# A change to a kernel

A Trainium2 kernel in raw Bass. Each change is traced through the code before it is run; then its result is given, and at the end why.

## The inputs

From the reference program:

~~~python
D_MODEL = 2048
BATCH = 1
SEQ = 256
DEPTH = 2
GDN_HEADS = 16
GDN_HEAD_DIM = 128
GDN_WIDTH = GDN_HEADS * GDN_HEAD_DIM
GDN_CHUNK = 64
CONV_K = 4
CONV_CH = 3 * GDN_WIDTH
SWA_Q_HEADS = 32
SWA_KV_HEADS = 4
SWA_HEAD_DIM = 64
SWA_GROUP = SWA_Q_HEADS // SWA_KV_HEADS
SWA_WIDTH = SWA_Q_HEADS * SWA_HEAD_DIM
SWA_KV_WIDTH = SWA_KV_HEADS * SWA_HEAD_DIM
WINDOW = 128
SWA_BLOCK = 128
ROPE_THETA = 10000.0
NORM_EPS = 1e-6
L2_EPS = 1e-6
SPLIT_SIZES = (CONV_CH, GDN_HEADS, GDN_HEADS, GDN_WIDTH,
               SWA_WIDTH, SWA_KV_WIDTH, SWA_KV_WIDTH, SWA_WIDTH,
               D_MODEL, D_MODEL)
IN_COLS = CONV_CH + 2 * GDN_HEADS + GDN_WIDTH + 2 * SWA_WIDTH + 2 * SWA_KV_WIDTH + 2 * D_MODEL
DEPTH_2 = 1
GRID_W = 64
D_ATTN = D_MODEL // 2
HEAD_DIM = 128
N_ATTN_HEADS = D_ATTN // HEAD_DIM
WIN_R = 8
WIN_C = 16
D_REC = D_MODEL - D_ATTN
REC_BLOCKS = 8
REC_BLOCK_W = D_REC // REC_BLOCKS
CONV_W = 4
C_RG = 8.0
D_IN_PROJ = 3 * D_ATTN + 2 * D_REC
D_PLE = 256
def setup_inputs(seed=0):
    out = dict(first_inputs(seed))
    for name, value in second_inputs(seed + 1).items():
        if name != "x":
            out[name + "_2"] = value
    return out
def setup_inputs(seed=0):
    import zlib
    import numpy as np
    out = dict(_drawn_inputs(seed))
    spreads = {}
    factors = {'norm_w': 3.577,
     'gdn_norm_w': 4.21,
     'swa_sinks': 8.0,
     'g_mix_pre_2': 2.748,
     'rpb_2': 8.0,
     'b_rg_a_2': 60.222,
     'b_rg_i_2': 30.931,
     'g_attn_out_2': 17.029,
     'g_rec_out_2': 16.956,
     'g_mix_post_2': 3.901,
     'g_ffn_pre_2': 3.738,
     'g_ffn_post_2': 18.267,
     'g_ple_pre_2': 32.152,
     'g_ple_post_2': 25.147,
     'conv_b_2': 4.267}
    for name, (base, spread) in spreads.items():
        noise = np.random.default_rng([zlib.crc32(name.encode()), seed]).standard_normal(out[name].shape)
        drawn = base * np.exp(spread * noise) if base else spread * noise
        out[name] = __import__('jax').numpy.asarray(drawn.astype(out[name].dtype))
    for name, factor in factors.items():
        out[name] = (out[name] * factor).astype(out[name].dtype)
    return out
~~~

## The kernel

This version passes the check below. Parts that the changes do not touch are left out, as marked.

~~~python
from contextlib import ExitStack
import numpy as np
import concourse.bass as bass
from concourse import mybir
F32 = mybir.dt.float32
F32R = mybir.dt.float32r
I32 = mybir.dt.int32
ALU = mybir.AluOpType
ACT = mybir.ActivationFunctionType
AX = mybir.AxisListType
P = 128
D = 2048
KT = D // P
T = 256
LAYERS = 2
HEADS = 16
PAIRS = HEADS // 2
KV = 4
DFF = 5632
FF_GROUPS = DFF // P // 4
# ... lines 21 to 24 left out
Q_PRE, Q_GDN, Q_END, Q_SWA, Q_OUT = 2, 2 * PAIRS, 8, 2 * KV, 4
Q_LAYER = Q_PRE + Q_GDN + Q_END + Q_SWA + Q_END + Q_OUT
Q_NA, Q_RG, Q_MIX, Q_FF, Q_PLE = 6, 4, 4, 3 * FF_GROUPS, 4
Q_SECOND = LAYERS * Q_LAYER
N_Q = Q_SECOND + Q_NA + Q_RG + Q_MIX + Q_FF + Q_PLE
CONST_AT, CONST_N = {}, 0
# ... lines 31 to 36 left out
PAR_AT, PAR_N = {}, 0
# ... lines 38 to 41 left out
SEC_AT, SEC_N = {}, 0
# ... lines 43 to 47 left out
class Steps:
# ... lines 49 to 54 left out
    def start(self, who):
        self.seen[who] = []
        if who == "act":
            self.seen["dma"] = []
    def done(self, inst, who, step):
        seen = self.seen.setdefault(who, [])
        assert step not in seen, (self.stage, who, step)
        seen.append(step)
        known = self.places.setdefault(who, [])
        if step not in known:
            known.append(step)
        assert known.index(step) == len(seen) - 1, (self.stage, who, step)
        inst.then_inc(self.sems[who], 16 if who == "dma" else 1)
    def wait_runs(self, eng, who, runs):
        assert who in self.seeded, (self.stage, who)
        eng.wait_ge(self.sems[who], runs * len(self.places.get(who, [])) + 1)
    def seed(self, eng, who):
        if who in self.seeded:
            eng.sem_inc(self.sems[who], 1)
    def wait(self, eng, who, step, run=0):
        known = self.places.get(who, [])
        at = known.index(step) + 1 if step in known else 1
        unit = 16 if who == "dma" else 1
        eng.wait_ge(self.sems[who], (run * len(known) + at) * unit + (1 if who in self.seeded else 0))
def build_program(nc, places, x_t, c_t, pos, stream, ada, ple_w, ple_x, rg_w, rpb, consts, params, params2, out_t, until=None):
    ctx = ExitStack()
    with ctx:
        def sb(name, shape, dt=F32):
            return ctx.enter_context(nc.sbuf_tensor(name, shape, dt))
        def sem(name):
# ... lines 85 to 94 stand in the diff
        C = sb("C", [P, CONST_N])
        PAR = sb("PAR", [P, LAYERS, PAR_N])
        SEC = sb("SEC", [P, SEC_N])
        WS = sb("WS", [P, 7168])
        KR = sb("KR", [P, KV, T])
        VB = sb("VB", [P, 2, KV * 64])
        ROPE = sb("ROPE", [P, 2, T])
        CA = sb("CA", [P, KT])
        MOD = sb("MOD", [P, 48])
        NW = sb("NW", [P, KT])
# ... lines 105 to 107 left out
        PB = [ctx.enter_context(nc.psum_tensor(f"bank{i}", [P, 512], F32)) for i in range(8)]
        G = PB[0:2]
# ... lines 110 to 112 left out
        def const(name, a=0, b=None):
            at, n = CONST_AT[name]
            return C[:, at + a:at + (n if b is None else b)]
        def par(l, name, a=0, n=None):
            at, m = PAR_AT[name]
            return PAR[:, l, bass.ds(at + a, m if n is None else n)]
        def sec(name, a=0, n=None):
            at, m = SEC_AT[name]
            return SEC[:, bass.ds(at + a, m if n is None else n)]
        def ws(at, *shape, of=WS):
            n = int(np.prod(shape))
            v = of[:, at:at + n]
            if len(shape) == 2:
                v = v.rearrange("p (a b) -> p a b", b=shape[1])
            if len(shape) == 3:
                v = v.rearrange("p (a b c) -> p a b c", b=shape[1], c=shape[2])
            return v
# ... lines 130 to 134 left out
        lo_ready = sem("lo_ready")
        half_used = sem("half_used")
        tile_ready = sem("tile_ready")
        tile_taken = sem("tile_taken")
        const_in = sem("const_in")
        mod_ready = sem("mod_ready")
# ... lines 141 to 151 left out
        st_norm = stage("norm")
# ... lines 153 to 162 left out
        st_out = stage("out", seeded=("dve",))
        st_post, st_na, st_rgset, st_rg = stage("post"), stage("na", seeded=("pool",)), stage("rgset"), stage("rg", seeded=("pe", "dve"))
        st_gu, st_dn, st_zero, st_ple, st_gate = stage("gu", seeded=("dve",)), stage("dn", seeded=("dve",)), stage("zero"), stage("ple"), stage("gate", seeded=("dve",))
# ... lines 166 to 187 left out
        def pe_half(pe, q, sbk, k, fill, bank, xh, xl, token_major=False, between=None, tiles=None):
            out = G[bank]
            pe.wait_ge(lo_ready, q * 8 + (2 * sbk + k + 1))
            if k == 0:
                pe.wait_ge(tile_taken, fill + 1)
            s = (2 * sbk + k) % 4
            for j in range(KT // 2):
                if j == KT // 4 and between:
                    between()
                kt = k * (KT // 2) + j
                if tiles and kt % 4 == 0:
                    tiles(kt // 4)
                wh, wl = Wh[:, s, j * P:(j + 1) * P], Wl[:, s, j * P:(j + 1) * P]
                first, last = kt == 0, kt == KT - 1
                if token_major:
                    for tt in range(2):
                        o = out[:, tt * P:(tt + 1) * P]
                        ah, al = xh[:, kt, tt * P:(tt + 1) * P], xl[:, kt, tt * P:(tt + 1) * P]
                        pe.matmul(o, ah, wh, start=first and tt == 0, stop=False, skip_group_check=True)
                        pe.matmul(o, ah, wl, start=False, stop=False, skip_group_check=True)
                        mm = pe.matmul(o, al, wh, start=False, stop=last, skip_group_check=True)
                else:
                    pe.matmul(out[:, 0:T], wh, xh[:, kt, :], start=first, stop=False)
# ... lines 211 to 216 stand in the diff
            act.wait_ge(half_used, q * 8 + (n - 3))
            act.copy(Wh[:, n % 4, :], raw[:, (sbk + 2) % 4, k * (D // 2):(k + 1) * (D // 2)]).then_inc(hi_ready, 1)
        def dve_low(dve, q, sbk, k):
            n = 2 * sbk + 4 + k
            dve.wait_ge(hi_ready, q * 8 + n + 1)
            dve.tensor_tensor(Wl[:, n % 4, :], raw[:, (sbk + 2) % 4, k * (D // 2):(k + 1) * (D // 2)],
                              Wh[:, n % 4, :].bitcast(F32), ALU.subtract).then_inc(lo_ready, 1)
        def act_tile(act, q, sbk):
            act.wait_ge(half_used, q * 8 + (2 * sbk + 2))
        block = ctx.enter_context(nc.Block())
        @block.sync
        def _(sp):
# ... lines 229 to 232 left out
            sp.dma_start(Y[:, 0:1, :].bitcast(I32), pos).then_inc(const_in, 16)
            sp.dma_start(X[:], x_t).then_inc(x_in, 16)
            for s in range(4):
                sp.dma_start(raw[:, s, :], stream[s]).then_inc(landed[s], 16)
            with sp.Fori(1, N_Q if until is None else until) as q:
                for s in range(4):
                    sp.wait_ge(lo_ready, q * 8 + (2 * s - 6))
                    sp.dma_start(raw[:, s, :], stream[q * 4 + s]).then_inc(landed[s], 16)
            sp.wait_ge(x_final, 1)
            sp.dma_start(out_t, X[:]).then_inc(out_done, 16)
            sp.wait_ge(out_done, 16)
        def act_norm(act, run, src, wcol, bcol, split=False):
# ... lines 245 to 261 left out
        def dve_norm(dve, run, src, split=False):
# ... lines 263 to 273 left out
        def pe_norm(pe, run, split=False, whole=True):
# ... lines 275 to 283 left out
            if whole:
                S.wait(pe, "dve", "lo3", run)
        def normed(pe, run):
            return lambda g: st_norm.wait(pe, "dve", f"lo{g}", run)
# ... lines 288 to 296 left out
        def dve_setup(dve):
# ... lines 298 to 307 left out
            last, at = "turns", 0
            for n, part in enumerate(TWO_PI_PARTS):
                S.wait(dve, "dve", last)
                S.done(dve.scalar_tensor_tensor(rx[:, 2 + n % 2, :], rx[:, 1, :], -part, rx[:, at, :], ALU.mult, ALU.add), "dve", f"less{n}")
                last, at = f"less{n}", 2 + n % 2
# ... lines 313 to 327 left out
        def act_ada(act, l):
            st_out.wait_runs(act, "dve", l * Q_OUT)
            st_setup.wait(act, "dve", "signed_sin")
            with act.Fori(0, 2) as third:
                for kt in range(KT):
                    s = kt % 4
                    act.wait_ge(ada_used, l * 32 + third * 16 + kt + 1)
                    act.dma_start(ada_ring[s], ada[l, kt * P:(kt + 1) * P, bass.ds(third * D, D)]).then_inc(ada_in[s], 16)
        def dve_ada(dve, l):
            S = st_ada
            dve.wait_ge(const_in, 80)
            with dve.Fori(0, 2) as third:
                S.start("dve")
                for kt in range(KT):
                    s = kt % 4
                    dve.wait_ge(ada_in[s], (l * 8 + third * 4 + (kt // 4 + 1)) * 16)
                    if kt == 0:
                        i = dve.tensor_scalar(ada_acc, ada_ring[s], CA[:, 0:1], None, ALU.mult)
                    else:
                        dve.wait_ge(ada_used, l * 32 + third * 16 + kt + 4)
# ... lines 348 to 353 left out
            dve.scalar_tensor_tensor(NW[:], MOD[:, 16:32], 1.0, par(l, "norm_w"), ALU.add, ALU.mult).then_inc(mod_ready, 1)
# ... lines 355 to 365 left out
        def act_gate_slabs(act, l, j):
            for x in range(2):
                act.wait_ge(gm_used, l * GM + (j * 2 + (x + 2)))
                act.dma_start(gm_slab[x], ada[l, bass.ds(j * (2 * P) + x * P, P), 2 * D:3 * D]).then_inc(gm_in[x], 16)
        def dve_gate_slabs(dve, l, j):
            for x in range(2):
                dve.wait_ge(gm_in[x], (l * (KT // 2) + (j + 1)) * 16)
                dve.wait_ge(gm_used, l * GM + (j * 2 + (x + 3)))
                dve.scalar_tensor_tensor(gm_acc, gm_slab[x], CA[:, bass.ds(j * 2 + x, 1)], gm_acc, ALU.mult, ALU.add).then_inc(gm_used, 1)
# ... lines 375 to 380 left out
        def dve_gate(dve, l):
# ... lines 382 to 385 left out
            dve.tensor_scalar(MOD[:, 32:48], MOD[:, 32:48], 0.5, None, ALU.mult).then_inc(mod_ready, 1)
# ... lines 387 to 389 left out
        def pe_pre(pe, l):
            S = st_pre
            S.start("pe")
            for b in range(8):
                for k in range(2):
                    if b in (4, 5):
                        pe_half(pe, l * Q_LAYER + b // 4, b % 4, k, l * 184 + b, b % 2, Hh, Hl, token_major=True)
                    else:
                        pe_half(pe, l * Q_LAYER + b // 4, b % 4, k, l * 184 + b, b % 2, Hh, Hl,
                                tiles=normed(pe, l) if b == 0 else None)
                if b == 5:
                    for i in range(2):
                        pe.wait_ge(tile_taken, l * 184 + (2 * i + 4))
# ... lines 403 to 408 left out
        def act_pre(act, l):
            S = st_pre
            S.start("act")
            q = l * Q_LAYER
            for b in range(8):
                act_cast(act, q + b // 4, b % 4, 0)
                act_cast(act, q + b // 4, b % 4, 1)
                act_tile(act, q + b // 4, b % 4)
                src = G[b % 2]
                if b < 4:
                    act.copy(kx[:, b, :], src[:, 0:T]).then_inc(tile_taken, 1)
                elif b < 6:
                    act.copy(VB[:, :, (b - 4) * P:(b - 3) * P], src[:, 0:T].rearrange("p (t c) -> p t c", t=2)).then_inc(tile_taken, 1)
                elif b == 6:
                    act.activation(ba[:, 0, :], src[0:HEADS, 0:T], ACT.Identity, scale=-1.0, bias=const("zero")[0:HEADS]).then_inc(tile_taken, 1)
                else:
                    act.activation(ba[:, 1, :], src[0:HEADS, 0:T], ACT.Identity, bias=par(l, "dt")[0:HEADS]).then_inc(tile_taken, 1)
            act.wait_ge(tile_taken, l * 184 + 8 + 2)
# ... lines 427 to 429 left out
            S.done(act.activation(ba_abs, ba_abs, ACT.Exp, scale=-1.0), "act", "exp_b")
# ... lines 431 to 441 left out
        def dve_pre(dve, l):
# ... lines 443 to 445 left out
            st_norm.wait(dve, "dve", "lo3", l)
            S.done(dve.memset(cin[:, :, 0:3], 0.0), "dve", "zero")
            for b in range(8):
                dve_low(dve, q + b // 4, b % 4, 0)
                dve_low(dve, q + b // 4, b % 4, 1)
                if b == 5:
                    dve.wait_ge(tile_taken, l * 184 + 6)
# ... lines 453 to 472 left out
        LEVEL, SCAN = 5, 10
# ... lines 474 to 574 left out
        def act_gdn(act, l, i, gemm, chain):
# ... lines 576 to 580 left out
            def work(n):
                if n == 0:
                    st_cv.wait(act, "dve", "conv3_3", r)
                    S.done(act.activation(tmp[:, 0:4, :], cs[:, 0:4, :], ACT.Tanh, scale=0.5), "act", "tanh")
                    S.wait_runs(act, "dve", r)
                    S.done(act.dma_start(gb[:], rows_d[:, bass.ds(c * 2, 2), :].partition_broadcast(P)), "dma", "gb")
                    S.done(act.activation(zs, zin, ACT.Tanh, scale=0.5), "act", "tanh_z")
                    S.wait(act, "dve", "silu", r)
                    S.done(act.activation(tmp[:, 0:4, :], cs[:, 0:4, :], ACT.Square), "act", "sq")
                if n == 3:
                    S.wait(act, "pe", "ssq", r)
                    for h in range(2):
                        S.done(act.activation(tmp[:, 2 * h:2 * h + 2, :], B[h][:, :].rearrange("p (a b) -> p a b", b=T), ACT.Ln, bias=const("eps4")), "act", f"ln{h}")
                    for h in range(2):
                        S.wait(act, "act", f"ln{h}", r)
                        S.done(act.activation(tmp[:, 2 * h:2 * h + 2, :], tmp[:, 2 * h:2 * h + 2, :], ACT.Exp, scale=-0.5,
                                              bias=const("zero" if h else "lnq")), "act", f"rs{h}")
                if n == 3:
                    S.wait(act, "pool", "E2", r)
                    S.done(act.activation(E[:, :, :], E[:, :, :], ACT.Exp, scale=-1.0), "act", "decay")
                    S.wait(act, "dve", "conv5_3", r)
                    S.done(act.activation(tmp[:, 4:6, :], cs[:, 4:6, :], ACT.Tanh, scale=0.5), "act", "tanh_v")
                    S.done(act.activation(cdec, gb[:, 0, :, 63::64], ACT.Exp), "act", "cdec")
                    S.wait(act, "act", "cdec", r)
                    S.done(act.activation(gb[:, 0], gb[:, 0], ACT.Exp), "act", "exp_gc")
                if n == SCAN:
                    S.wait(act, "pe", "U", r)
                    S.done(act.copy(U[:], u4(B[0][:, :])), "act", "U")
                if n == SCAN + 4:
                    S.wait(act, "pe", "o3", r)
                    S.done(act.activation(osq, B[5][:, :].rearrange("p (a b) -> p a b", b=T), ACT.Square), "act", "osq")
                    S.done(act.copy(ot, B[5][:, :].rearrange("p (a b) -> p a b", b=T)), "act", "ot")
                if n == SCAN + 5:
                    S.wait(act, "pe", "ossq", r)
                    S.done(act.activation(osq, B[4][:, :].rearrange("p (a b) -> p a b", b=T), ACT.Ln, scale=1.0 / P, bias=const("eps")), "act", "o_ln")
                    S.wait(act, "act", "o_ln", r)
                    S.done(act.activation(osq, osq, ACT.Exp, scale=-0.5, bias=const("zero")), "act", "o_rs")
            for n in range(16):
                if chain:
                    work(n)
                if gemm:
                    b, k = n // 2, n % 2
                    act_cast(act, q + b // 4, b % 4, k)
                    if k:
# ... lines 625 to 629 left out
                        dst = zin[:, b, :] if b < 2 else cin[:, b - 2, 3:3 + T]
                        act.copy(dst, G[b % 2][:, 0:T]).then_inc(tile_taken, 1)
            if gemm:
                act.wait_ge(tile_taken, l * 184 + 8 + i * 8 + 8 + 2)
# ... lines 634 to 654 left out
        def dve_gdn(dve, l, i, gemm, chain):
# ... lines 656 to 670 left out
            def before(n):
                if n == 0:
                    S.wait(dve, "act", "tanh", r)
# ... lines 674 to 681 left out
                if LEVEL <= n < LEVEL + 5:
                    s = 2 << (n - LEVEL)
                    at = 64 * (n - LEVEL)
# ... lines 685 to 703 left out
            def after(n):
# ... lines 705 to 725 left out
                if LEVEL <= n < LEVEL + 5:
# ... lines 727 to 729 left out
                    if n < LEVEL + 4:
                        S.wait(dve, "pe", f"MZ{s}", r)
                        mm = upper(Mm, s)
# ... lines 733 to 753 left out
            def next_conv(n):
                if n == SCAN + 3:
                    st_cv.start("dve")
                if n == SCAN + 4:
                    if chain:
                        S.wait(dve, "pe", "o3", r)
                    dve.wait_ge(tile_taken, l * 184 + 8 + i * 8 + 6 + 2)
# ... lines 761 to 763 left out
            for n in range(16):
                if chain:
                    before(n)
                if gemm and (n or not chain):
                    late = 1 if chain else 0
                    dve_low(dve, q + (n - late) // 8, (n - late) // 2 % 4, (n - late) % 2)
# ... lines 770 to 773 left out
            if gemm and chain:
                dve_low(dve, q + 1, 3, 1)
# ... lines 776 to 782 stand in the diff
                if half == 0:
                    st_gdn.wait(pe, "dve", "o_lo", l * PAIRS + PAIRS - 1)
                else:
# ... lines 786 to 796 stand in the diff
                S.start("act")
                if half == 0:
                    act_gate_slabs(act, l, j)
                r, q = l * Q_END + j, l * Q_LAYER + q0 + j
                S.wait_runs(act, "dve", r)
# ... lines 802 to 812 stand in the diff
            with dve.Fori(0, Q_END) as j:
                S.start("dve")
                r, q = l * Q_END + j, l * Q_LAYER + q0 + j
# ... lines 816 to 828 stand in the diff
        Pm = [ws(4096, 2, 384), ws(4864, 2, 384)]
        qsin = ws(4096, 4, T)
# ... lines 831 to 835 left out
        def pe_swa(pe, l, g, gemm, chain):
            S, q = st_swa, l * Q_LAYER + Q_PRE + Q_GDN + Q_END + 2 * g
# ... lines 838 to 841 left out
            def before(n):
                if n == 0:
                    pe.wait_ge(tile_taken, l * 184 + 104 + c * 8 + 8 + 2)
# ... lines 845 to 883 left out
        def act_swa(act, l, g, gemm, chain):
# ... lines 885 to 889 left out
            def work(n):
                t = n // 4
                if n == 0:
                    S.done(act.activation(zsb, zx, ACT.Tanh, scale=0.5), "act", "tanh_z")
                    S.done(act.copy(kg, KR[:, bass.ds(c, 1), :].rearrange("p a b -> p (a b)")), "act", "kg")
                    S.done(act.copy(vg, VB[:, :, bass.ds(c * 64, 64)]), "act", "vg")
                if n % 4 == 2 and n < 16:
                    S.wait(act, "dve", f"negm{t}", r)
                    for h in range(2):
                        for x, (a, b) in enumerate(((0, 128), (128, 384))):
                            m = 2 * h + x
                            S.done(act.activation(Pm[t % 2][:, h, a:b], Pm[t % 2][:, h, a:b], ACT.Exp, scale=0.125,
                                                  bias=negm[:, m:m + 1], accum_out=den[:, m:m + 1]), "act", f"exp{t}_{m}")
                    S.done(act.activation(esink, esink, ACT.Exp), "act", f"esink{t}")
                if n % 4 == 0 and n:
                    t = n // 4 - 1
                    S.wait(act, "pe", f"turn{t}", r)
                    for h in range(2):
                        x = act.copy(PT[:, h, :], B[2 + h][:, 0:384])
                    S.done(x, "act", f"PT{t}")
                if n % 4 == 2 and n > 2:
                    t = n // 4 - 1
                    S.wait(act, "dve", f"o{t}", r)
                    S.done(act.copy(Oh[:, bass.ds(c * 4 + t, 1), :].rearrange("p a b -> p (a b)"), of), "act", f"hi{t}")
            for n in range(16):
                if chain:
                    work(n)
                if gemm:
                    b, k = n // 2, n % 2
                    act_cast(act, q + b // 4, b % 4, k)
                    if k:
                        if chain and b == 0:
                            S.wait(act, "dve", "rot", r)
                        act_tile(act, q + b // 4, b % 4)
                        dst = zx[:, b, :] if b < 4 else qx[:, b - 4, :]
                        act.copy(dst, G[b % 2][:, 0:T]).then_inc(tile_taken, 1)
            if gemm:
                act.wait_ge(tile_taken, l * 184 + 104 + g * 8 + 8 + 2)
            if chain:
                work(16)
                work(18)
        def dve_swa(dve, l, g, gemm, chain):
            S, q = st_swa, l * Q_LAYER + Q_PRE + Q_GDN + Q_END + 2 * g
# ... lines 933 to 936 left out
            def before(n):
                t = n // 4
                if n == 0:
                    dve.wait_ge(tile_taken, l * 184 + 104 + c * 8 + 8 + 2)
# ... lines 941 to 975 left out
                if n % 4 == 2 and n > 2:
# ... lines 977 to 983 left out
                    at = bass.ds(c * 4 + t, 1)
# ... lines 985 to 991 left out
            if gemm and chain:
                dve_low(dve, q + 1, 3, 1)
            if chain:
                before(18)
        def act_out(act, l):
            S = st_y
            S.start("act")
            S_end = st_end[1]
            S_end.wait(act, "dve", "y", l * Q_END + Q_END - 1)
# ... lines 1001 to 1015 stand in the diff
            for g in range(4):
                S.wait(dve, "act", f"hi{g}", l)
# ... lines 1018 to 1032 stand in the diff
            with pe.Fori(0, Q_OUT) as j:
# ... lines 1034 to 1040 stand in the diff
            for g in range(4):
                S.wait(pe, "act", f"sq{g}", run)
                for j in range(4 * g, 4 * g + 4):
                    i = pe.matmul(B[0][:, 0:T], ones, sq_of[:, j, :], start=j == 0, stop=j == KT - 1)
            S.done(i, "pe", "sum")
        def act_post(act, run, src):
# ... lines 1047 to 1076 left out
        Q2, F2 = Q_SECOND, LAYERS * 184
        def pe_na(pe, i):
            S = st_na
            S.start("pe")
            for h in range(5):
                x = (h - 1) % 2
                if h:
                    pe.wait_ge(tile_taken, i * 12 + (F2 + 3 * h + 2))
# ... lines 1085 to 1105 left out
        def act_na(act, i):
            S = st_na
            S.start("act")
            for h in range(5):
                x = (h - 1) % 2
                for n in range(6):
# ... lines 1112 to 1126 left out
                    if h and n == 5:
                        S.wait(act, "pe", f"pv{h - 1}", i)
                        S.done(act.copy(Y[:, bass.ds(i * 4 + (h - 1), 1), :].rearrange("p a b -> p (a b)"), B[3][:, 0:T]), "act", f"o{h - 1}")
                    if h < 4:
# ... lines 1131 to 1133 left out
                        if k:
                            if h >= 2 and n == 1:
                                S.wait(act, "pe", f"score{h - 2}", i)
                            if h >= 2 and n == 5:
                                S.wait(act, "pe", f"pv{h - 2}", i)
                            act_tile(act, q, b % 4)
                            src = G[b % 2][:, 0:T]
                            if n == 5:
                                act.copy(vh[h % 2], src.rearrange("p (t c) -> p t c", t=2)).then_inc(tile_taken, 1)
                            else:
                                act.copy((qh, kh)[n // 2][h % 2], src).then_inc(tile_taken, 1)
        def pool_na(pool, i):
# ... lines 1146 to 1191 left out
        def dve_rgset(dve):
# ... lines 1193 to 1200 left out
            at = SEC_AT["b_a"][0]
# ... lines 1202 to 1222 left out
        def act_rg(act, i, gemm, chain):
# ... lines 1224 to 1227 left out
            for b in range(4):
                if chain and b == 0:
                    S.wait_runs(act, "pe", r)
                    S.done(act.dma_start(rgw, rg_w[:, bass.ds(r * 2, 2), :]), "dma", "rgw")
                    act.wait_ge(tile_taken, r * 4 + (F_R + 4 + 2))
# ... lines 1233 to 1255 left out
                if gemm:
# ... lines 1257 to 1259 left out
                    dst = yin[:, b // 2, :] if b % 2 else xin[:, b // 2, 2:2 + T]
                    act.copy(dst, G[b % 2][:, 0:T]).then_inc(tile_taken, 1)
        def dve_rg(dve, i, gemm, chain):
# ... lines 1263 to 1266 left out
            for b in range(4):
                if chain and b == 0:
                    S.wait_runs(dve, "dve", r)
                    dve.wait_ge(tile_taken, r * 4 + (F_R + 4 + 2))
# ... lines 1271 to 1298 left out
                if chain and b == 3:
# ... lines 1300 to 1307 left out
                        S.done(dve.tensor_tensor_scan(hh[:, 2 * m + 1, ::-1], aa[:, 2 * m + 1, ::-1], gi_t[:, 2 * m + 1, ::-1], 0.0, ALU.mult, ALU.add), "dve", f"bwd{m}")
                    S.wait(dve, "dve", "bwd1", r)
# ... lines 1310 to 1333 stand in the diff
        Q_F, F_F = Q_M + Q_MIX, F_M + 16
        Q_P, F_P = Q_F + Q_FF, F_F + 16 * FF_GROUPS
        fg, ft, fu = ws(0, 4, T), ws(1024, 4, T), ws(2048, 4, T)
        fd = [ws(3072, 2, T), ws(3584, 2, T)]
        fo = ws(4096, 4, T)
# ... lines 1339 to 1345 stand in the diff
            S.start("act")
            S.wait_runs(act, "dve", run)
# ... lines 1348 to 1360 stand in the diff
            S.done(act.copy(Oh[:, 4 * par_:4 * par_ + 4, :], fo), "act", "hi")
        def dve_gu(dve, q, f, run):
            st_gu.start("dve")
# ... lines 1364 to 1372 stand in the diff
            S.wait(dve, "act", "hi", run)
            S.done(dve.tensor_tensor(Ol[:, 4 * par_:4 * par_ + 4, :], fo, Oh[:, 4 * par_:4 * par_ + 4, :].bitcast(F32), ALU.subtract), "dve", "lo")
        def pe_dn(pe, q, f, run, par_, hidden):
            st_gu.wait(pe, "dve", "lo", run)
            for b in range(4):
                for k in range(2):
                    pe.wait_ge(lo_ready, q * 8 + (2 * b + k + 1))
                    pe.wait_ge(tile_taken, f + (2 * b + k + 1))
                    s = (2 * b + k) % 4
                    for t in range(2):
                        for x in range(4):
                            at = (t * 4 + x) * P
                            o = G[k][:, t * T:(t + 1) * T]
                            wh, wl = Wh[:, s, at:at + P], Wl[:, s, at:at + P]
# ... lines 1387 to 1390 left out
                    m.then_inc(half_used, 1)
        def act_dn(act, q, f, run, par_, hidden):
            S = st_dn
            S.start("act")
            for b in range(4):
                for k in range(2):
                    act_cast(act, q, b, k)
                    h = 2 * b + k
                    if h < 2:
                        S.wait_runs(act, "dve", run)
                    else:
                        S.wait(act, "dve", f"y{h - 2}", run)
                    act.wait_ge(half_used, q * 8 + (h + 1))
                    act.copy(fd[k], G[k][:, :].rearrange("p (a b) -> p a b", b=T)).then_inc(tile_taken, 1)
                if b == 1 and hidden:
                    act_hidden(act, *hidden)
        def dve_dn(dve, q, f, run, par_, hidden):
            S = st_dn
            S.start("dve")
            for b in range(4):
                for k in range(2):
                    dve_low(dve, q, b, k)
                    h = 2 * b + k
                    dve.wait_ge(tile_taken, f + (h + 1 + 2))
# ... lines 1415 to 1429 left out
        plw, px, pg = ws(0, KT, 2 * P), ws(4096, 2, T), ws(4608, 4, T)
# ... lines 1431 to 1440 left out
        def act_ple(act):
            S = st_ple
            S.start("act")
            st_norm.wait(act, "pe", "sum", 5)
            S.done(act.dma_start(plw, ple_w), "dma", "ple_w")
            S.done(act.dma_start(px, ple_x), "dma", "ple_x")
# ... lines 1447 to 1456 stand in the diff
            with pe.Fori(0, 2) as i:
                pe_na(pe, i)
            pe_rg(pe, 0, True, False)
            with pe.Fori(1, Q_RG) as i:
# ... lines 1461 to 1474 stand in the diff
            act_post(act, 0, X)
            st_post.wait(act, "dve", "x3", 0)
            act_norm(act, 2, X, sec("mix_pre"), None)
            with act.Fori(0, 2) as i:
# ... lines 1479 to 1482 left out
            with act.Fori(1, Q_RG) as i:
                act_rg(act, i, True, True)
            act_rg(act, Q_RG, False, True)
# ... lines 1486 to 1496 stand in the diff
            act_norm(act, 4, X, sec("ffn_pre"), None)
            st_norm.wait(act, "dve", "lo3", 4)
            feed_forward(act, act_gu, act_hidden, act_dn)
            st_dn.wait(act, "dve", "y7", FF_GROUPS - 1)
            act_post(act, 2, Y)
            st_post.wait(act, "dve", "x3", 2)
# ... lines 1503 to 1514 stand in the diff
            dve_post(dve, 0, X, "final", False)
            st_post.wait(dve, "dve", "x3", 0)
            dve_norm(dve, 2, X)
            with dve.Fori(0, 2) as i:
# ... lines 1519 to 1521 left out
            with dve.Fori(1, Q_RG) as i:
                dve_rg(dve, i, True, True)
# ... lines 1524 to 1530 stand in the diff
            st_norm.wait(dve, "act", "hi3", 4)
            st_norm.wait(dve, "dve", "lo3", 4)
            st_zero.start("dve")
            st_zero.done(dve.memset(Y[:], 0.0), "dve", "zero_y")
            st_zero.wait(dve, "dve", "zero_y")
            feed_forward(dve, dve_gu, dve_hidden, dve_dn)
            st_dn.wait(dve, "dve", "y7", FF_GROUPS - 1)
            dve_post(dve, 2, Y, "ffn_post", True)
            st_post.wait(dve, "dve", "x3", 2)
# ... lines 1540 to 1552 stand in the diff
            dve.tensor_scalar(RS[0:1, 0, 0:1], RS[0:1, 0, 0:1], 1.0, None, ALU.mult).then_inc(x_final, 1)
        @block.gpsimd
        def _(pool):
            seed(pool, "pool")
            with pool.Fori(0, LAYERS) as l:
                with pool.Fori(0, PAIRS) as c:
                    pool_gdn(pool, l, c + 1)
            with pool.Fori(0, 2) as i:
# ... lines 1561 to 1582 left out
        def _(act):
            act.sem_inc(tile_taken, 2)
# ... lines 1585 to 1587 left out
            for n in range(4):
                act.wait_ge(landed[n // 2], 16)
                act.copy(Wh[:, n, :], raw[:, n // 2, (n % 2) * (D // 2):(n % 2 + 1) * (D // 2)]).then_inc(hi_ready, 1)
            with act.Fori(0, LAYERS) as l:
                act_ada(act, l)
                act.wait_ge(mod_ready, l * 2 + 1)
# ... lines 1594 to 1610 left out
        def _(dve):
            seed(dve, "dve")
            dve_setup(dve)
            for n in range(4):
                dve.wait_ge(hi_ready, n + 1)
                dve.tensor_tensor(Wl[:, n, :], raw[:, n // 2, (n % 2) * (D // 2):(n % 2 + 1) * (D // 2)], Wh[:, n, :].bitcast(F32), ALU.subtract).then_inc(lo_ready, 1)
# ... lines 1617 to 1643 left out
def constants():
    c = np.zeros((P, CONST_N), np.float32)
    def put(name, v):
        at, n = CONST_AT[name]
# ... lines 1648 to 1670 left out
    half = np.float32(32)
# ... lines 1672 to 1678 left out
def stream_of(x):
    out = []
    for l in range(LAYERS):
# ... lines 1682 to 1690 left out
        gated = [np.stack([blocks(g), blocks(np.asarray(p[l]))], 1).reshape(32, P, D) for g, p in ((ga, x["proj_a"]), (gb, x["proj_b"]))]
# ... lines 1692 to 1712 left out
def arrays_of(x):
# ... lines 1714 to 1727 left out
    at = np.arange(T)
# ... lines 1729 to 1754 left out
~~~

## The check

Each version is built for the chip and then run in the instruction-level simulator with its race detector on. The run must end, and the outputs must be finite and agree with the reference within bounds. A version can fail by a data race, a semaphore race, a deadlock, NaN or inf, wrong values, a read of memory that it has not written, or a refusal by the build. The simulator fills memory that was never written with NaN and refuses most reads of bytes that still belong to an earlier tile.

## Change 1, to the kernel above

~~~diff
--- before.py
+++ after.py
@@ -85,10 +85,9 @@
             return ctx.enter_context(nc.semaphore(name))
         X = sb("X", [P, KT, T])
         Y = sb("Y", [P, KT, T])
-        Hh = sb("Hh", [P, KT, T], F32R)
-        Hl = sb("Hl", [P, KT, T], F32R)
-        Oh = sb("Oh", [P, KT, T], F32R)
-        Ol = sb("Ol", [P, KT, T], F32R)
+        H = sb("H", [P, KT, 2, T], F32R)
+        O = sb("O", [P, KT, 2, T], F32R)
+        Hh, Hl, Oh, Ol = H[:, :, 0, :], H[:, :, 1, :], O[:, :, 0, :], O[:, :, 1, :]
         raw = sb("raw", [P, 4, D])
         Wh = sb("Wh", [P, 4, D // 2], F32R)
         Wl = sb("Wl", [P, 4, D // 2], F32R)
@@ -211,6 +210,24 @@
                     pe.matmul(out[:, 0:T], wh, xl[:, kt, :], start=False, stop=False)
                     mm = pe.matmul(out[:, 0:T], wl, xh[:, kt, :], start=False, stop=last)
             mm.then_inc(half_used, 1)
+        def pe_wide(pe, q, sbk, k, fill, bank, x, tiles=None):
+            out = G[bank]
+            pe.wait_ge(lo_ready, q * 8 + (2 * sbk + k + 1))
+            if k == 0:
+                pe.wait_ge(tile_taken, fill + 1)
+            s = (2 * sbk + k) % 4
+            for j in range(KT // 2):
+                kt = k * (KT // 2) + j
+                if tiles and kt % 4 == 0:
+                    tiles(kt // 4)
+                wh, wl = Wh[:, s, j * P:(j + 1) * P], Wl[:, s, j * P:(j + 1) * P]
+                pe.matmul(out[:, :], wh, x[:, kt, :, :], start=kt == 0, stop=False)
+                mm = pe.matmul(out[:, 0:T], wl, x[:, kt, 0, :], start=False, stop=kt == KT - 1)
+            mm.then_inc(half_used, 1)
+        def dve_tile(dve, q, sbk, fill, bank, dst):
+            dve.wait_ge(half_used, q * 8 + (2 * sbk + 2))
+            dve.wait_ge(tile_taken, fill + 2)
+            return dve.tensor_reduce(dst, G[bank][:, :].rearrange("p (x t) -> p t x", x=2), AX.X, ALU.add).then_inc(tile_taken, 1)
         def act_cast(act, q, sbk, k):
             n = 2 * sbk + 4 + k
             act.wait_ge(landed[(sbk + 2) % 4], (q + ((sbk + 2) // 4 + 1)) * 16)
@@ -776,7 +793,7 @@
             if chain:
                 S.wait(dve, "act", "o_hi", r)
                 S.done(dve.tensor_tensor(Ol[:, bass.ds(c * 2, 2), :], ot, Oh[:, bass.ds(c * 2, 2), :].bitcast(F32), ALU.subtract), "dve", "o_lo")
-        ev, ev2 = ws(0, 4, T), ws(1024, 2, T)
+        ev, ev2, et = ws(0, 4, T), ws(1024, 2, T), ws(5632, 2, T)
         def pe_end(pe, l, half):
             q0, f0 = (Q_PRE + Q_GDN, 72) if half == 0 else (Q_PRE + Q_GDN + Q_END + Q_SWA, 136)
             with pe.Fori(0, Q_END) as j:
@@ -786,11 +803,10 @@
                     st_swa.wait(pe, "dve", "lo3", l * KV + KV - 1)
                 for b in range(4):
                     for k in range(2):
-                        xh, xl = (Oh, Ol) if b % 2 else (Hh, Hl)
-                        pe_half(pe, l * Q_LAYER + q0 + j, b, k, l * 184 + f0 + j * 4 + b, b % 2, xh, xl)
+                        pe_wide(pe, l * Q_LAYER + q0 + j, b, k, l * 184 + f0 + j * 4 + b, b % 2, O if b % 2 else H)
         def act_end(act, l, half):
             S = st_end[half]
-            q0 = Q_PRE + Q_GDN if half == 0 else Q_PRE + Q_GDN + Q_END + Q_SWA
+            q0, f0 = (Q_PRE + Q_GDN, 72) if half == 0 else (Q_PRE + Q_GDN + Q_END + Q_SWA, 136)
             if half == 0:
                 st_gdn.wait(act, "dve", "o_lo", l * PAIRS + PAIRS - 1)
             with act.Fori(0, Q_END) as j:
@@ -802,11 +818,9 @@
                 for b in range(4):
                     act_cast(act, q, b, 0)
                     act_cast(act, q, b, 1)
-                    act_tile(act, q, b)
                     if b % 2:
-                        act.copy(ev[:, b, :], G[b % 2][:, 0:T]).then_inc(tile_taken, 1)
-                    else:
-                        act.activation(ev[:, b, :], G[b % 2][:, 0:T], ACT.Tanh, scale=0.5).then_inc(tile_taken, 1)
+                        act.wait_ge(tile_taken, l * 184 + f0 + j * 4 + (b + 2))
+                        S.done(act.activation(et[:, b // 2, :], ev[:, b - 1, :], ACT.Tanh, scale=0.5), "act", f"tanh{b // 2}")
         def dve_end(dve, l, half):
             S = st_end[half]
             q0, f0 = (Q_PRE + Q_GDN, 72) if half == 0 else (Q_PRE + Q_GDN + Q_END + Q_SWA, 136)
@@ -816,13 +830,15 @@
                 for b in range(4):
                     dve_low(dve, q, b, 0)
                     dve_low(dve, q, b, 1)
+                    dve_tile(dve, q, b, l * 184 + f0 + j * 4 + b, b % 2, ev[:, b, :])
                     if half == 0 and b == 0:
                         dve_gate_slabs(dve, l, j)
                 dve.wait_ge(tile_taken, l * 184 + f0 + j * 4 + 4 + 2)
+                S.wait(dve, "act", "tanh1", r)
                 if half == 0:
-                    S.done(dve.scalar_tensor_tensor(Y[:, bass.ds(j * 2, 2), :], ev[:, 0::2, :], 1.0, ev[:, 1::2, :], ALU.add, ALU.mult), "dve", "y")
+                    S.done(dve.scalar_tensor_tensor(Y[:, bass.ds(j * 2, 2), :], et, 1.0, ev[:, 1::2, :], ALU.add, ALU.mult), "dve", "y")
                 else:
-                    S.done(dve.scalar_tensor_tensor(ev2, ev[:, 0::2, :], 1.0, ev[:, 1::2, :], ALU.add, ALU.mult), "dve", "part")
+                    S.done(dve.scalar_tensor_tensor(ev2, et, 1.0, ev[:, 1::2, :], ALU.add, ALU.mult), "dve", "part")
                     S.wait(dve, "dve", "part", r)
                     S.done(dve.tensor_tensor(Y[:, bass.ds(j * 2, 2), :], Y[:, bass.ds(j * 2, 2), :], ev2, ALU.add), "dve", "y")
         qx, zx, qr, zsb = ws(0, 4, T), ws(1024, 4, T), ws(2048, 4, T), ws(3072, 4, T)
@@ -1001,15 +1017,11 @@
             for g in range(4):
                 S.done(act.copy(Hh[:, 4 * g:4 * g + 4, :], Y[:, 4 * g:4 * g + 4, :]), "act", f"hi{g}")
             q0 = Q_PRE + Q_GDN + 2 * Q_END + Q_SWA
-            act.wait_ge(mod_ready, l * 2 + 2)
             with act.Fori(0, Q_OUT) as j:
                 q = l * Q_LAYER + q0 + j
-                st_out.wait_runs(act, "dve", l * Q_OUT + j)
                 for b in range(4):
                     act_cast(act, q, b, 0)
                     act_cast(act, q, b, 1)
-                    act_tile(act, q, b)
-                    act.activation(ev[:, b, :], G[b % 2][:, 0:T], ACT.Copy, scale=MOD[:, bass.ds(j * 4 + (32 + b), 1)]).then_inc(tile_taken, 1)
         def dve_out(dve, l):
             S = st_y
             S.start("dve")
@@ -1018,15 +1030,18 @@
                 S.done(dve.tensor_tensor(Hl[:, 4 * g:4 * g + 4, :], Y[:, 4 * g:4 * g + 4, :],
                                          Hh[:, 4 * g:4 * g + 4, :].bitcast(F32), ALU.subtract), "dve", f"lo{g}")
             q0 = Q_PRE + Q_GDN + 2 * Q_END + Q_SWA
+            dve.wait_ge(mod_ready, l * 2 + 2)
             with dve.Fori(0, Q_OUT) as j:
                 st_out.start("dve")
-                q = l * Q_LAYER + q0 + j
+                q, f = l * Q_LAYER + q0 + j, l * 184 + 168 + j * 4
                 for b in range(4):
                     dve_low(dve, q, b, 0)
                     dve_low(dve, q, b, 1)
-                dve.wait_ge(tile_taken, l * 184 + 168 + j * 4 + 4 + 2)
-                at = bass.ds(j * 4, 4)
-                st_out.done(dve.tensor_tensor(X[:, at, :], X[:, at, :], ev, ALU.add), "dve", "x")
+                    dve_tile(dve, q, b, f + b, b % 2, ev[:, b, :])
+                    dve.wait_ge(tile_taken, f + (b + 3))
+                    at = bass.ds(j * 4 + b, 1)
+                    i = dve.scalar_tensor_tensor(X[:, at, :], ev[:, b:b + 1, :], MOD[:, bass.ds(j * 4 + (32 + b), 1)], X[:, at, :], ALU.mult, ALU.add)
+                st_out.done(i, "dve", "x")
             st_out.wait(dve, "dve", "x", l * Q_OUT + Q_OUT - 1)
         def pe_out(pe, l):
             q0 = Q_PRE + Q_GDN + 2 * Q_END + Q_SWA
@@ -1034,7 +1049,7 @@
                 st_y.wait(pe, "dve", "lo3", l)
                 for b in range(4):
                     for k in range(2):
-                        pe_half(pe, l * Q_LAYER + q0 + j, b, k, l * 184 + 168 + j * 4 + b, b % 2, Hh, Hl)
+                        pe_wide(pe, l * Q_LAYER + q0 + j, b, k, l * 184 + 168 + j * 4 + b, b % 2, H)
         def pe_post(pe, run):
             S = st_post
             S.start("pe")
@@ -1310,24 +1325,25 @@
                     S.done(dve.tensor_tensor(xc, hh[:, 0::2, :], hh[:, 1::2, :], ALU.add), "dve", "both")
                     S.wait(dve, "dve", "both", r)
                     S.done(dve.scalar_tensor_tensor(Y[:, bass.ds(r * 2 + 8, 2), :], xc, 0.25, gel, ALU.mult, ALU.mult), "dve", "rec")
-        def gemm_loop(eng, who, q0, f0, count, xh, xl, ready, evac=None, work=None):
+        def gemm_loop(eng, who, q0, f0, count, evac=None, work=None):
             with eng.Fori(0, count) as j:
-                gemm_body(eng, who, j + q0, j, j * 4 + f0, xh, xl, ready, evac, work)
-        def gemm_body(eng, who, q, j, f, xh, xl, ready, evac, work, ahead=4):
+                gemm_body(eng, who, j + q0, j, j * 4 + f0, evac, work)
+        def gemm_body(eng, who, q, j, f, evac, work, ahead=4):
             for b in range(4):
                 if who == "pe":
-                    ready(eng)
                     for k in range(2):
-                        pe_half(eng, q, b, k, f + b, b % 2, xh, xl)
+                        pe_wide(eng, q, b, k, f + b, b % 2, H)
                 if who == "act":
                     if b < ahead:
                         act_cast(eng, q, b, 0)
                         act_cast(eng, q, b, 1)
-                    act_tile(eng, q, b)
-                    evac(j, b, G[b % 2][:, 0:T])
-                if who == "dve" and b < ahead:
-                    dve_low(eng, q, b, 0)
-                    dve_low(eng, q, b, 1)
+                    if work:
+                        work(j, b, f)
+                if who == "dve":
+                    if b < ahead:
+                        dve_low(eng, q, b, 0)
+                        dve_low(eng, q, b, 1)
+                    dve_tile(eng, q, b, f + b, b % 2, evac(j, b))
             if who == "dve" and work:
                 work(j, f)
         Q_M, F_M = Q_R + Q_RG, F_R + 16
@@ -1339,7 +1355,7 @@
         def pe_gu(pe, q, f, run):
             for b in range(8):
                 for k in range(2):
-                    pe_half(pe, q + b // 4, b % 4, k, f + b, b % 2, Hh, Hl,
+                    pe_wide(pe, q + b // 4, b % 4, k, f + b, b % 2, H,
                             tiles=normed(pe, 4) if b == 0 and isinstance(run, int) else None)
         def act_gu(act, q, f, run):
             S = st_gu
@@ -1348,13 +1364,9 @@
             for b in range(8):
                 act_cast(act, q + b // 4, b % 4, 0)
                 act_cast(act, q + b // 4, b % 4, 1)
-                act_tile(act, q + b // 4, b % 4)
-                src = G[b % 2][:, 0:T]
-                if b % 2 == 0:
-                    S.done(act.activation(ft[:, b // 2, :], src, ACT.Tanh, scale=0.5), "act", f"t{b}")
-                    act.copy(fg[:, b // 2, :], src).then_inc(tile_taken, 1)
-                else:
-                    act.copy(fu[:, b // 2, :], src).then_inc(tile_taken, 1)
+                if b % 2:
+                    act.wait_ge(tile_taken, f + (b + 2))
+                    S.done(act.activation(ft[:, b // 2, :], fg[:, b // 2, :], ACT.Tanh, scale=0.5), "act", f"t{b}")
         def act_hidden(act, f, run, par_):
             S = st_gu
             S.wait(act, "dve", "f", run)
@@ -1364,9 +1376,11 @@
             for b in range(8):
                 dve_low(dve, q + b // 4, b % 4, 0)
                 dve_low(dve, q + b // 4, b % 4, 1)
+                dve_tile(dve, q + b // 4, b % 4, f + b, b % 2, (fu if b % 2 else fg)[:, b // 2, :])
         def dve_hidden(dve, f, run, par_):
             S = st_gu
             dve.wait_ge(tile_taken, f + (8 + 2))
+            S.wait(dve, "act", "t7", run)
             S.done(dve.scalar_tensor_tensor(fo, ft, 1.0, fg, ALU.add, ALU.mult), "dve", "silu")
             S.wait(dve, "dve", "silu", run)
             S.done(dve.scalar_tensor_tensor(fo, fo, 0.5, fu, ALU.mult, ALU.mult), "dve", "f")
@@ -1447,10 +1461,12 @@
             for j in range(KT):
                 S.wait(act, "pe", f"ple{j}")
                 S.done(act.activation(Y[:, j, :], B[1 + j % 4][:, 0:T], ACT.Copy, scale=0.5), "act", f"ple{j}")
-        def ple_gate_evac(act):
-            def evac(j, b, src):
-                act.activation(pg[:, b, :], src, ACT.Tanh, scale=0.5).then_inc(tile_taken, 1)
-            return evac
+        def act_gate_tanh(act):
+            def work(j, b, f):
+                st_gate.start("act") if b == 0 else None
+                act.wait_ge(tile_taken, f + (b + 3))
+                st_gate.done(act.activation(pg[:, b, :], pg[:, b, :], ACT.Tanh, scale=0.5), "act", f"tanh{b}")
+            return work
         def pe_second(pe):
             pe_post(pe, 0)
             pe_norm(pe, 2)
@@ -1461,14 +1477,14 @@
                 pe_rg(pe, i, True, True)
             pe_rg(pe, Q_RG, False, True)
             pe_norm(pe, 3, split=True)
-            gemm_loop(pe, "pe", Q_M, F_M, Q_MIX, Hh, Hl, lambda e: None)
+            gemm_loop(pe, "pe", Q_M, F_M, Q_MIX)
             pe_post(pe, 1)
             pe_norm(pe, 4, whole=False)
             feed_forward(pe, pe_gu, None, pe_dn)
             pe_post(pe, 2)
             pe_norm(pe, 5)
             pe_ple(pe)
-            gemm_loop(pe, "pe", Q_P, F_P, Q_PLE, Hh, Hl, lambda e: None)
+            gemm_loop(pe, "pe", Q_P, F_P, Q_PLE)
             pe_post(pe, 3)
         def act_second(act):
             st_out.wait(act, "dve", "x", LAYERS * Q_OUT - 1)
@@ -1486,11 +1502,7 @@
             st_rg.wait(act, "dve", "rec", Q_RG - 1)
             at = SEC_AT["attn_out"][0]
             act_norm(act, 3, Y, SEC[:, at:at + 16], None, split=True)
-            def into_y(j, b, src):
-                act.copy(Y[:, bass.ds(j * 4 + b, 1), :].rearrange("p a b -> p (a b)"), src).then_inc(tile_taken, 1)
-            with act.Fori(0, Q_MIX) as j:
-                st_norm.wait(act, "dve", "lo3", 3)
-                gemm_body(act, "act", j + Q_M, j, j * 4 + F_M, Hh, Hl, None, into_y, None)
+            gemm_loop(act, "act", Q_M, F_M, Q_MIX)
             act.wait_ge(tile_taken, F_M + 16 + 2)
             act_post(act, 1, Y)
             st_post.wait(act, "dve", "x3", 1)
@@ -1503,12 +1515,10 @@
             act_norm(act, 5, X, sec("ple_pre"), None)
             st_norm.wait(act, "dve", "lo3", 5)
             act_ple(act)
-            ev_ = ple_gate_evac(act)
+            gate_tanh = act_gate_tanh(act)
             with act.Fori(0, Q_PLE - 1) as j:
-                st_gate.wait_runs(act, "dve", j)
-                gemm_body(act, "act", j + Q_P, j, None, Hh, Hl, None, ev_, None)
-            st_gate.wait_runs(act, "dve", Q_PLE - 1)
-            gemm_body(act, "act", Q_P + Q_PLE - 1, Q_PLE - 1, None, Hh, Hl, None, ev_, None, ahead=2)
+                gemm_body(act, "act", j + Q_P, j, j * 4 + F_P, None, gate_tanh)
+            gemm_body(act, "act", Q_P + Q_PLE - 1, Q_PLE - 1, F_P + 12, None, gate_tanh, ahead=2)
             st_gate.wait(act, "dve", "gated", Q_PLE - 1)
             act_post(act, 3, Y)
         def dve_second(dve):
@@ -1524,7 +1534,9 @@
             dve_rg(dve, Q_RG, False, True)
             st_rg.wait(dve, "dve", "rec", Q_RG - 1)
             dve_norm(dve, 3, Y, split=True)
-            gemm_loop(dve, "dve", Q_M, F_M, Q_MIX, None, None, None)
+            st_norm.wait(dve, "dve", "lo3", 3)
+            gemm_loop(dve, "dve", Q_M, F_M, Q_MIX, lambda j, b: Y[:, bass.ds(j * 4 + b, 1), :].rearrange("p a b -> p (a b)"))
+            dve.wait_ge(tile_taken, F_M + 16 + 2)
             dve_post(dve, 1, Y, "mix_post", True)
             st_post.wait(dve, "dve", "x3", 1)
             dve_norm(dve, 4, X)
@@ -1540,13 +1552,13 @@
             dve_norm(dve, 5, X)
             def gated(j, f):
                 st_gate.start("dve")
-                dve.wait_ge(tile_taken, f + (4 + 2))
+                st_gate.wait(dve, "act", "tanh3", j)
                 at = bass.ds(j * 4, 4) if not isinstance(j, int) else slice(4 * j, 4 * j + 4)
                 st_gate.done(dve.scalar_tensor_tensor(Y[:, at, :], pg, 1.0, Y[:, at, :], ALU.add, ALU.mult), "dve", "gated")
             st_ple.wait(dve, "act", f"ple{KT - 1}")
             with dve.Fori(0, Q_PLE - 1) as j:
-                gemm_body(dve, "dve", j + Q_P, j, j * 4 + F_P, None, None, None, None, gated)
-            gemm_body(dve, "dve", Q_P + Q_PLE - 1, Q_PLE - 1, F_P + 12, None, None, None, None, gated, ahead=2)
+                gemm_body(dve, "dve", j + Q_P, j, j * 4 + F_P, lambda j, b: pg[:, b, :], gated)
+            gemm_body(dve, "dve", Q_P + Q_PLE - 1, Q_PLE - 1, F_P + 12, lambda j, b: pg[:, b, :], gated, ahead=2)
             st_gate.wait(dve, "dve", "gated", Q_PLE - 1)
             dve_post(dve, 3, Y, "ple_post", True)
             st_post.wait(dve, "dve", "x3", 3)
~~~

### Trace

1. The diff, in order.
 - Buffers: `Hh`, `Hl`, `Oh`, `Ol` become strided views of `H`, `O` `[P, KT, 2, T]` F32R; bytes per partition are unchanged.
 - `pe_wide`: 512-column matmuls into `G[bank]`; uses `lo_ready`, `tile_taken`, `half_used`.
 - `dve_tile`: VectorE adds both halves of `G[bank]` and increments `tile_taken`.
 - `et = ws(5632, 2, T)`; `pe_end`, `act_end`, `dve_end`: DVE evacuates into `ev`, ACT does tanh into `et`.
 - `act_out`, `dve_out`, `pe_out`: DVE evacuates and updates `X` with `MOD`.
 - `gemm_loop`, `gemm_body`: DVE evacuates, ACT keeps casts and optional `work`.
 - `pe_gu`, `act_gu`, `dve_gu`, `dve_hidden`: DVE fills `fg`, `fu`; ACT tanh to `ft`.
 - Gate and mix stages in the second block: `pg`, `Y` filled by DVE.

2. Arithmetic of `pe_wide`. `x[:, kt, :, :]` is 2 x 256 contiguous elements, 512 fp32 outputs, one 2 KiB bank. Columns 0:256 gather wh·xh and wl·xh; columns 256:512 gather wh·xl. `start=kt == 0` is only on the first wide matmul, so it clears the bank once, and the narrow one adds onto bits already set. The reduce over `"p (x t) -> p t x"` gives wh·xh + wl·xh + wh·xl, the same three terms as `pe_half`. No matmul with `stop=True` writes columns 256:512; the Trainium skill's PSUM page says that on hardware `last_mm` has no observable effect and a synchronised mid-group read is allowed. Values close.

3. Operand legality. `tensor_reduce` reads one PSUM tensor and writes fp32 SBUF: legal for VectorE. `scalar_tensor_tensor` in `dve_out` has SBUF inputs starting at partition 0. `MOD` column `j*4 + 32 + b` runs 32 to 47. Legal.

4. Numbering of `tile_taken`. ACT seeds 2, so with tiles 0..F-1 taken the value is F+2. PE before fill F waits F+1 (tile F-2 taken, same bank). `dve_tile` waits `fill + 2`, that is, all earlier tiles taken, so a DVE increment always follows every earlier ACT increment. Is the opposite direction guarded, an ACT increment after the last DVE increment? Previously ACT made every increment in program order, and `act_tile` waits only `half_used`. This needs each DVE-to-ACT transition.

5. End loops. For half 0, l=0, j=0: f=72. ACT at b=1 waits 75, tile 73's predecessor 72 taken, then reads `ev[0]`; at b=3 waits 77, tile 74 taken, reads `ev[2]`. DVE waits 78 and `tanh1` before reading `et`. `S.wait_runs(act, "dve", r)` protects `et` from the next trip. A middle trip j=4 shifts by 16; the last, j=7, has fills 100..103 and ACT leaves after waiting 104, so tile 102 is taken but not tile 103. The next stage is the first swa gemm with fills from 104, evacuated by `act.copy(...).then_inc(tile_taken, 1)`.

6. Is tile 103 (DVE) ordered before tile 104's ACT increment? PE fill 104 waits 105: tile 102. Its `lo_ready` needs come from `dve_low` with n=8 and 9, issued at b=2, before `dve_tile` of b=3. `act_cast` waits `landed` (whose reload waits on lo halves of earlier blocks) and `half_used`. None passes through DVE's tile 103. The call order and the gate-sum code between the two stages are left out and might add an edge, so this transition stays open.

7. Placement of `et`. `et` occupies 5632..6144. The positions of `gm_slab` and `gm_acc` are in left-out lines; nothing printed shows an overlap. For half 1, swa temporaries near there are dead once PE has passed `lo3`, before any tile reaches ACT's tanh. No finding.

8. `dve_out`. Tile b is waited as `f + (b + 3)`: tile f+b taken, count f+b+1, correct. The last increment `x` sits on the final update, and DVE is a FIFO. Next users wait `x`. `mod_ready` is now waited by DVE. The next ACT evacuations come in the next layer after `st_out.wait_runs`, or in the second block after `st_out.wait`, so out-to-ACT is ordered.

9. Feed-forward, gu. With base f, tiles f..f+7 are DVE's. ACT at b=7 waits `f + 9`: tile f+6 taken, then does `t7` from `fg[3]`. `dve_hidden` waits `t7` and f+10. `fg` is refilled by DVE only after its own `dve_hidden`; `ft` is protected by `S.wait_runs`. Inside the stage all is ordered.

10. Feed-forward, gu to dn. `act_dn` still increments `tile_taken` from ACT. The body of `feed_forward` is left out, but `act_dn`, `dve_dn` and `pe_dn` take `hidden` and ACT runs `act_hidden(act, *hidden)` at b == 1; with `par_` alternating the `Oh` groups, a dn of group g-1 follows gu of group g and hides group g's product. Then `st_gu.wait(pe, "dve", "lo", run)` names group g-1 and says nothing of gu g's last tile.

11. Numbers for that transition: let dn's base be F, gu's last tile F-1 on bank 1. PE h=0 waits F+1 (tile F-2 taken); its `lo_ready` was raised at gu b=6, before `dve_tile` of b=7. PE fills bank 0 and raises `half_used`. ACT for h=0 runs `act_cast`, `S.wait_runs(act, "dve", run)` (earlier dn runs only), the `half_used` wait, then `act.copy(fd[k], ...)` with an increment. No edge from DVE's tile F-1 exists among these. The value is F+1 before either; both DVE's increment for F-1 and ACT's for F can make it F+2.

12. PE h=1 waits `tile_taken >= f + (2*b + k + 1)` = F+2, meant as tile F-1 taken. ACT's increment for tile F alone can meet it, while DVE still reads `G[1]`; PE would then overwrite that bank. Its `lo_ready` for half 1 also comes from gu b=6, so it adds no order. This is a wait that different increments can meet, with a bank conflict behind it. Timing favours DVE, since PE spends a whole half on h=0, but that is no ordering.

13. The other stages. Mix: DVE takes all 16 tiles and ACT waits `F_M + 16 + 2` before `act_post`; closed. First gu follows DVE-only mix tiles. dn to the next gu goes ACT to DVE, guarded by `fill + 2`. Gate: ACT waits `f + (b + 3)` per tile, DVE waits `tanh3`.

14. Weighing. Arithmetic and operands hold. The weak point is `tile_taken`, now raised by two engines with a guard only on the DVE side. The swa transition may meet it first unless unseen lines order it; the gu-to-dn transition shows it on the printed waits, given the call order implied by `hidden`. The semaphore is the first thing at fault, before the PSUM access that follows. The forecast is a semaphore race, tempered by the left-out call sequences.

Verdict before the run: it fails with a semaphore race (chance of passing: 35 in 100).

### Result

The version failed with a semaphore race.

~~~text
SemaphoreRace: Activation (I-8596) increments semaphore 109:tile_taken from 106 to 107 and is not ordered after DVE (I-14983)'s wait for it >= 106, which can be met by DVE (I-12202) (incremented it to 106) and also by this update: on hardware the wait may pass after either.
~~~

## Why change 1 failed

Another version passed the same check. Against the failing version (the hunks that bear on the fault; 4 others are left out):

~~~diff
--- before.py
+++ after.py
@@ -937,6 +939,8 @@
                         if chain and b == 0:
                             S.wait(act, "dve", "rot", r)
                         act_tile(act, q + b // 4, b % 4)
+                        if b == 0:
+                            act.wait_ge(tile_taken, l * 184 + 104 + g * 8 + 2)
                         dst = zx[:, b, :] if b < 4 else qx[:, b - 4, :]
                         act.copy(dst, G[b % 2][:, 0:T]).then_inc(tile_taken, 1)
             if gemm:
@@ -1415,6 +1421,8 @@
                     else:
                         S.wait(act, "dve", f"y{h - 2}", run)
                     act.wait_ge(half_used, q * 8 + (h + 1))
+                    if h == 0:
+                        act.wait_ge(tile_taken, f + 2)
                     act.copy(fd[k], G[k][:, :].rearrange("p (a b) -> p a b", b=T)).then_inc(tile_taken, 1)
                 if b == 1 and hidden:
                     act_hidden(act, *hidden)
~~~

The message fits the last half-0 trip, l=0, j=7. Its tiles are 100..103. DVE's `dve_tile` for tile 103 raises `tile_taken` to 106 (likely I-12202), and `dve.wait_ge(tile_taken, l * 184 + f0 + j * 4 + 4 + 2)` asks for 72+28+6 = 106 (likely I-14983). The next tile, 104, belongs to ACT: `act.copy(dst, G[b % 2][:, 0:T]).then_inc(tile_taken, 1)` in `act_swa`. ACT has waited only for 105 in `act_end`. PE's fill 104 also needs only 105 and `lo_ready` counts raised earlier. ACT can therefore increment without DVE's tile 103 and meet the 106. In the old kernel ACT evacuated both stages, so one engine's program order protected the count.

The rule is the message's: an update that could meet a wait must be ordered after that wait or after the increments that the wait counted. The repair's `act.wait_ge(tile_taken, l * 184 + 104 + g * 8 + 2)` is 106 at g=0, so ACT cannot add before DVE did. That cures it. The twin, `if h == 0` with `f + 2` in `act_dn`, closes the gu-to-dn case.

A chip could be harmed (not run, and timing makes it rare). DVE could read `ev[3]` early, as the Trainium skill's Vector page says same-engine read-after-write needs a semaphore. PE's fill 105 could also enter bank 1 under DVE's read, a collision on the PSUM page.

The trace in hindsight. Step 6 decided it: it names tile 103 by DVE against tile 104 by ACT, the pair the message's 106 and 107 give, and leaves it open only for left-out lines. Step 12 describes the same mechanism at gu-to-dn, with PE's wait as the victim; the message names DVE's wait. The passing version guards that place too, so it does not have this second fault.

Step 5 is false in one number: "ACT leaves after waiting 104". The wait is 72+28+(3+2) = 105; its conclusion that tile 102 is taken holds.

Step 7 rested on unseen slab positions, and step 10 on the unseen `feed_forward` order. The result settles the doubt of step 6; the gu-to-dn race was not reached by this run.

To carry over. When evacuation of some stages moves to another engine while all stages share one counting semaphore, check both handovers at every stage boundary: the first increment of the new engine must be ordered after the previous engine's last increment, for example by a wait for its count, or after the waits that it could otherwise meet.
